# A change to a kernel

A Trainium2 kernel in raw Bass. Each change is traced through the code before it is run; then its result is given, and at the end why.

## The inputs

From the reference program:

~~~python
D_MODEL = 1024
BATCH = 1
SEQ = 256
DEPTH = 1
N_HEADS_A = 8
N_KV_HEADS_A = 2
HEAD_DIM_A = 64
IDX_HEADS = 8
IDX_DIM = 64
TOPK_MAX = 256
Q_BLOCK = 128
CONV_CH = 512
CONV_WIDTH = 31
N_MEM = 256
MEM_HEADS = 4
MEM_HEAD_DIM = 128
N_BRANCHES = 3
N_GROUPS = 4
EXPERTS_PER_GROUP = 8
N_EXPERTS = N_GROUPS * EXPERTS_PER_GROUP
TOP_K_INNER = 2
D_FF_EXPERT = 256
ROPE_THETA = 10000.0
EPS = 1e-6
SPLIT_SIZES = (
    N_HEADS_A * HEAD_DIM_A,
    N_KV_HEADS_A * HEAD_DIM_A,
    N_KV_HEADS_A * HEAD_DIM_A,
    IDX_HEADS * IDX_DIM,
    IDX_DIM,
    IDX_HEADS,
    2 * CONV_CH,
    MEM_HEADS * MEM_HEAD_DIM,
    N_BRANCHES * D_MODEL,
)
IN_COLS = sum(SPLIT_SIZES)
DEPTH_2 = 2
HEAD_DIM = 64
MIX_WIDTH = D_MODEL
ATT_Q_HEADS = (MIX_WIDTH // 2) // HEAD_DIM
ATT_KV_HEADS = 2
ATT_GROUP = ATT_Q_HEADS // ATT_KV_HEADS
ATT_WIDTH = ATT_Q_HEADS * HEAD_DIM
ATT_KV_WIDTH = ATT_KV_HEADS * HEAD_DIM
WINDOW = 128
BLOCK = 128
RWKV_HEADS = (MIX_WIDTH // 4) // HEAD_DIM
N_MOD = 9
def setup_inputs(seed=0):
    out = dict(first_inputs(seed))
    for name, value in second_inputs(seed + 1).items():
        if name != "x":
            out[name + "_2"] = value
    return out
def setup_inputs(seed=0):
    import zlib
    import numpy as np
    out = dict(_drawn_inputs(seed))
    spreads = {}
    factors = {'b_gate': 8.0,
     'ln_b': 4.933,
     'g_mem': 3.443,
     'g_qm': 8.0,
     'g_km': 3.572,
     'b_re': 8.0,
     'att_q_gain_2': 7.604,
     'att_k_gain_2': 7.569,
     'att_sinks_2': 12.271,
     'rwkv_w_w2_2': 8.0,
     'rwkv_a0_2': 3.63,
     'rwkv_a_w2_2': 4.054,
     'rwkv_k_k_2': 2.67,
     'rwkv_gn_w_2': 3.482,
     'rwkv_gn_b_2': 21.868}
    for name, (base, spread) in spreads.items():
        noise = np.random.default_rng([zlib.crc32(name.encode()), seed]).standard_normal(out[name].shape)
        drawn = base * np.exp(spread * noise) if base else spread * noise
        out[name] = __import__('jax').numpy.asarray(drawn.astype(out[name].dtype))
    for name, factor in factors.items():
        out[name] = (out[name] * factor).astype(out[name].dtype)
    return out
~~~

## The kernel

This version passes the check below. Parts that the changes do not touch are left out, as marked.

~~~python
import math
from contextlib import ExitStack
from dataclasses import dataclass
import numpy as np
import concourse.bass as bass
from concourse import mybir
P = 128
D = 1024
KD = D // P
T = 256
NT = T // P
EPS = 1e-6
# ... lines 13 to 28 left out
ADA_COLS = 512
ADA_CHUNKS = 9 * D // ADA_COLS
KB = 256
DECAY_C = math.exp(-0.5)
KK_SHIFT = 24
def _constants():
# ... lines 35 to 66 left out
    parts = dict(eye=eye, ones=ones, small=small, half=half, rot=rot, dup0=dup0, dup1=dup1, cos=cos,
                 sin=sin, causal0=causal0, causal1=causal1, window1=window1, strict=strict, incl=incl,
                 reset=reset, before=(p[:, None] < p[None, :]).astype(np.float32),
                 iota=np.tile(p.astype(np.float32), (P, 1)), **{f"level{n}": v for n, v in enumerate(levels)})
# ... lines 71 to 74 left out
    return np.ascontiguousarray(np.concatenate(list(parts.values()), axis=1)), where
# ... lines 76 to 81 left out
SEMAPHORES = {
# ... lines 83 to 95 left out
    "act_step": "a step of its own chain", "params_more": "parameter columns of block 2, taps and biases", "params": "parameter columns", "c_act": "silu(c)",
    "sq": "four chunks of squares", "rs": "reciprocal norms", "ki_sq": "squares of the index key",
    "qka_sq": "squares of attention queries and key", "qkm_sq": "squares of memory queries and keys",
    "rl_ready": "rectified index logits", "glu_in": "conv value and gate", "att_exp": "exponentials and sums",
    "att_pT": "transposed probabilities", "oa_ready": "sparse attention output", "om_ready": "memory attention output",
    "swa_ready": "window attention output", "ob_ready": "conv branch output", "router_exp": "the router's exponentials",
    "silu_ready": "silu of a gate block", "praw_ready": "RWKV projections", "lora_in": "low-rank inputs",
    "sw_ready": "decay and rate sigmoids", "kk_sq": "squares of the removal key", "att_sq": "squares of q and k",
    "w_ready": "decay products", "sconv_in": "short conv inputs", "m1_ready": "first half of a doubling",
    "r_ready": "a chunk's right-hand side", "yc_sq": "squares of the centred output",
    "kdup_ready": "keys on both partition halves",
    "uhi_ready": "the high part of half of a unit's up weights", "dhi_ready": "that of its down weights",
    "gt_hi": "a step's turned activations, high part (or whole, for a gathered tile)",
    "hg_high": "the high part of a chunk of the gathered h", "y_copied": "half of a group's output, on chip",
# ... lines 110 to 116 stand in the diff
    "rs_used": "the reciprocal norms are used", "ki_normed": "index key, normed", "idx_roped": "index queries and key",
    "qka_normed": "queries and key, normed", "rl_used": "rectified logits are used", "qa_roped": "queries, rotated",
    "ka_roped": "key, rotated", "dsa_mask": "the mask of selected keys", "qkm_normed": "memory queries and keys, normed",
    "conv_y": "convolution output", "att_max": "scaled scores and their maxima", "att_p": "probabilities",
    "yc_ready": "centred output", "yn_ready": "scaled output", "merged": "gated sum of the branches",
    "x_ready": "a chunk of the residual", "x_ready_pe": "the last residual", "router_max": "the groups' maximum",
    "router_top2": "the two best experts' logits", "goh_ready": "each token's group, one-hot",
    "ids_ready": "the groups in the order of work", "perm_ready": "the gathering matrices",
    "cin_ready": "combine weights within a token's group", "cg_ready": "those of the gathered tokens",
    "phi_ready": "the high part of a slab of a split projection", "plo_ready": "and its low part",
    "gut": "a step's hidden activations", "ada_step": "one of eight parts of an adaLN chunk added",
    "ada_ready": "four adaLN columns", "state_ready": "the recurrent state",
    "pm_ready": "token-shifted projections", "kk_raw": "removal key before its norm", "cs_ready": "summed log decays",
    "kk_sum": "its clamped squared norm", "bonus_in": "r k r_k", "rwkv_in": "the recurrence's operands",
    "att_normed": "q and k, normed", "off_ready": "off-diagonal blocks", "solve_ready": "the inverses",
    "u_ready": "a chunk's solution", "y_ready": "the output on chip", "mix_ready": "RWKV output",
    "conv_ready": "short convolution's output",
# ... lines 134 to 140 stand in the diff
    kind: str
    group: int
    x: int
# ... lines 144 to 148 left out
    def split(self):
# ... lines 150 to 203 left out
def build(nc, a, out, dbg=None):
    F = mybir.dt.float32
# ... lines 206 to 211 left out
    with ctx:
        def sb(name, shape):
            return ctx.enter_context(nc.sbuf_tensor(name, shape, F))
        S = {name: ctx.enter_context(nc.semaphore(name)) for name in SEMAPHORES}
# ... lines 216 to 228 left out
        lora_g = sb("lora_g", [P, LAYERS, T])
        c_act = sb("c_act", [P, KD])
        modg = sb("modg", [P, LAYERS * 6, KD])
# ... lines 232 to 237 stand in the diff
        silu_at = nc.sbuf_base
        silu = sb("silu", [P, 2, T])
        gu = sb("gu", [P, 2, T])
# ... lines 241 to 246 left out
        region_at = (nc.sbuf_base + 31) // 32 * 32
        region = sb("region", [P, region_n])
        bank = [ctx.enter_context(nc.psum_tensor(f"bank{i}", [P, 512], F)) for i in range(8)]
        def C(name, lo=0, hi=None):
            at, w = CW[name]
            return const[:, at + lo:at + (w if hi is None else hi)]
# ... lines 253 to 275 left out
        def parts_at(name, shape, offset):
            return nc.alloc_sbuf_tensor_at(name, [P, *shape], FR, offset=offset)
        def over(name, view, shape=(SLAB,)):
            return parts_at(name, shape, region_at + 4 * (view.offset - region[:, 0:1].offset))
        slab_low = [parts_at(f"slab_low{n}", [SLAB], slab_at + 4 * SLAB * n) for n in range(SLOTS)]
        def zone(at, n):
            return region[:, at:at + n]
        def split_zone(name, at, shape):
            return parts_at(name, shape, region_at + 4 * at)
        d_raw = [zone(8 * KB * x, SLAB) for x in range(2)]
        d_low = [split_zone(f"d_low{x}", 8 * KB * x, [SLAB]) for x in range(2)]
        d_hi = [split_zone(f"d_hi{x}", (16 + 8 * x) * KB, [SLAB]) for x in range(2)]
        w_hi = [split_zone(f"w_hi{x}", (32 + 8 * x) * KB, [SLAB]) for x in range(3)]
# ... lines 289 to 300 stand in the diff
        ffn_ada = [zone((72 + 4 * x) * KB, 2 * ADA_COLS) for x in range(4)]
        gT_hi = [parts_at(f"gT_hi{b}", [2, T], silu_at + 4096 * b) for b in range(2)]
        gT_lo = [parts_at(f"gT_lo{b}", [2, T], silu_at + 4096 * b + 2048) for b in range(2)]
        gT_few = [nc.alloc_sbuf_tensor_at(f"gT_few{b}", [P, 2, P], F, offset=silu_at + 4096 * b)
# ... lines 305 to 335 left out
        def col(name, j=0, layer=None):
            tile, at, _ = par_at(name, layer)
            return tile[:, at + j:at + j + 1]
# ... lines 339 to 345 left out
        def route(name, t, n):
            at = ROUTE[name][0]
            return rscratch[:, t, at:at + n]
# ... lines 349 to 396 left out
        UNITS, SLOTS_OF = plan()
# ... lines 398 to 408 left out
        def place(s):
# ... lines 410 to 418 left out
        GROUPS = [(t, h) for t in range(NT) for h in (0, 1, 4, 5)]
        MEM_GROUPS = [(t, h) for t in range(NT) for h in (0, 2)]
# ... lines 421 to 426 left out
        def _(pe):
            w = Seen()
            n_slab = [0]
            def mm(o, lhsT, rhs, start=False):
                return nc.tensor.matmul(o, lhsT, rhs, start=start, stop=True, skip_group_check=True)
            def product(consumer):
                n = len(ring)
                if n >= RING:
                    who, k = ring[n - RING]
                    if who:
                        pe.wait_ge(S["read_by_" + who], k)
                b = n % RING
                ring.append((consumer, sum(r == consumer for r, _ in ring) + 1))
                (for_act if consumer == "act" else for_dve).append(b)
                return bank[b]
# ... lines 442 to 454 left out
            def transpose(o, in_, last=None):
                k = in_.shape[0]
                return nc.tensor.transpose(o, in_, C("eye")[0:k, 0:k])
# ... lines 458 to 461 left out
            def projection(rhs, nblocks, consumer, kc=KD, k=16, first=None, per_slab=None):
                per = per_slab or SLAB // (kc * P)
                here = {}
                def block(b):
# ... lines 466 to 469 left out
                    for j in range(kc):
                        if first and b == 0:
                            pe.wait_ge(S[first], w(first))
# ... lines 473 to 483 left out
            def project_split(blocks, w_hi, x_hi, x_lo, paced=False):
                for b in blocks:
                    if b % 2 == 0:
                        hi, lo = split_slab(b // 2, w_hi)
                    if paced and b == 0:
                        places = [product("act")[:, 0:T] for _ in range(2)]
                        for kc in range(KD):
                            pe.wait_ge(S["h_split"], w("h_split"))
# ... lines 492 to 510 left out
            def norm_sum(kc=KD):
                ps = product("act")
                for j in range(kc):
                    if j % 2 == 0:
                        pe.wait_ge(S["sq"], w("sq"))
                    m = mm(ps[:, 0:T], C("ones"), sq[:, j, :], j == 0)
                m.then_inc(S["for_act"], 1)
            def pair_sum(src, mat="half", consumer="act"):
                ps = product(consumer)
                n = src.shape[-1] if len(src.shape) == 2 else 2 * T
                mm(ps[:, 0:n], C(mat), src, True).then_inc(S["for_" + consumer], 1)
# ... lines 522 to 603 left out
            def bank_free(s, seg):
# ... lines 605 to 610 left out
                elif unit.split:
                    pe.wait_ge(S["gt_lo"], low_steps(old))
# ... lines 613 to 616 left out
            def ada_add(s, add, seg):
# ... lines 618 to 621 left out
                for b in range(4):
                    m = mm(o[:, T + b:T + b + 1], acc[:, b * P:(b + 1) * P], C("ones")[:, 0:1], True)
                summed[s] = n + 1
                return m
            def turn_step(s, add):
                o = place(s)
# ... lines 628 to 632 left out
                m.then_inc(S["tr_done"], 1)
            def ffn_sum(s, add, seg):
                if add is not None:
# ... lines 636 to 646 stand in the diff
                    m.then_inc(S["bank_done"], 1)
            def down_split(unit, first, middle=None, last=False):
                b = unit.u % 2
                pe.wait_ge(S["dlo_ready"], split_units(unit.u))
                pe.wait_ge(S["gt_lo"], low_steps(unit.steps[-1]))
                hi = d_hi[d_hi_of(unit)][:, :].rearrange("p (j d) -> p j d", j=2)
                lo = d_low[b][:, :].rearrange("p (j d) -> p j d", j=2)
                for j in range(2):
                    for d in range(KD):
                        o, c = bank[4 + d // 2][:, (d % 2) * T:(d % 2 + 1) * T], slice(d * P, (d + 1) * P)
                        mm(o, hi[:, j, c], gT_hi[b][:, j, :], first and j == 0 and d % 2 == 0)
# ... lines 658 to 680 left out
            def scatter(i):
                pe.wait_ge(S["y_copied"], 2 * i)
                for d in range(KD):
                    m = mm(bank[4 + d // 2][:, (d % 2) * T:(d % 2 + 1) * T], y_few[:, d * P:(d + 1) * P],
# ... lines 685 to 688 left out
            def down(unit, middle=None):
                if unit.split:
# ... lines 691 to 694 left out
            def moe():
                quiet()
                members = [u for u in UNITS if u.seg == 0]
# ... lines 698 to 709 stand in the diff
                        if kc == 3 and s == unit.steps[-1]:
                            m.then_inc(S["half_mid"], 1)
                        if kc == KD - 1:
                            m.then_inc(S["up_done"], 1)
# ... lines 714 to 720 stand in the diff
                down(members[-1])
                scatter(N_GROUP - 1)
                while len(ring) % RING:
                    ring.append((None, 0))
            def ffn(seg):
# ... lines 726 to 729 left out
                for unit, j, s, pending in SLOTS_OF[seg][:-1]:
# ... lines 731 to 733 left out
                    if s == s0:
                        for kc in range(KD):
                            pe.wait_ge(S["h_split"], w("h_split"))
# ... lines 737 to 806 left out
            mm(ps[:, 0:52], C("ones")[0:1, :], brow[0:1, :], True).then_inc(S["for_act"], 1)
# ... lines 808 to 872 left out
            both = [(own, g) for g in range(len(GROUPS))] + [(mem, g) for g in range(len(MEM_GROUPS))]
            for i in range(len(both) + 2):
# ... lines 875 to 885 left out
                if 1 <= i <= len(both):
                    (_, turn, _), g = both[i - 1]
                    turn(g)
                if i >= 2:
                    (_, _, output), g = both[i - 2]
                    output(g)
            pe.wait_ge(S["om_ready"], w("om_ready"))
            project(B1["om"], KD, "dve", kc=4)
# ... lines 894 to 914 stand in the diff
            for n, (mat, t, c) in enumerate((("ones", 0, 0), ("ones", 1, 0), ("before", 0, 1), ("ones", 0, 2),
# ... lines 916 to 922 stand in the diff
                for n, i in enumerate(group):
                    for t in range(NT):
                        m = transpose(ps[:, n * T + t * P:n * T + (t + 1) * P], perm[:, t, i * P:(i + 1) * P])
                m.then_inc(S["for_act"], 1)
            pe.wait_ge(S["cin_ready"], w("cin_ready"))
            ps = product("dve")
            for i in range(N_GROUP - 1):
                for t in range(NT):
                    m = mm(ps[:, i * 8:(i + 1) * 8], perm[:, t, i * P:(i + 1) * P], route("cin", t, 8),
# ... lines 932 to 934 left out
            for l in range(LAYERS):
                for part in range(2):
# ... lines 937 to 1076 left out
                    parts = [V["o"][:, j, :] for j in range(4)] + [V["yr"][:, j, :] for j in range(2)] \
# ... lines 1078 to 1110 left out
        def _(act):
# ... lines 1112 to 1123 left out
            def read(ins):
                ins.then_inc(S["read_by_act"], 1)
# ... lines 1126 to 1129 left out
            def evac(dst, src_cols=None, func=ACT.Copy, shape=None, **kw):
                ps = take()
                src = ps[:, 0:src_cols or T]
                if shape:
                    src = src.rearrange("p (a b) -> p a b", a=shape)
                read(nc.scalar.activation(dst, src, func, **kw))
            def rsqrt_of(ps_ap, dst, scale, bias, sem=None):
# ... lines 1137 to 1142 left out
                act.wait_ge(S["read_by_act"], w.n["read_by_act"])
# ... lines 1144 to 1147 left out
            def squares(src, dst=None):
                for x in range(0, src.shape[1], 2):
                    nc.scalar.activation(sq[:, x:x + 2, :], src[:, x:x + 2, :], ACT.Square)\
                        .then_inc(S["sq"], 1)
            def norm(glu_next=False, parts=None, shift=None):
                tables(LNEXP)
                for x in range(0, KD, 2):
                    act.wait_ge(S["x_ready"], w("x_ready", 2))
                    nc.scalar.activation(sq[:, x:x + 2, :], xT[:, x:x + 2, :], ACT.Square).then_inc(S["sq"], 1)
                rsqrt_of(take()[:, 0:T], rsB[:, 0:T], 1.0 / D, C("small", 0, 1), "rs")
                if glu_next:
                    split_h(shift=shift)
                else:
                    split_h(parts)
                    split_slab(mix_hi, 2)
            def attention(groups, sc, pr, pT, o, mem=False, sink=None):
# ... lines 1164 to 1178 left out
                def turned(g):
# ... lines 1180 to 1182 left out
                    act.wait_ge(S["read_by_act"], w.n["read_by_act"])
# ... lines 1184 to 1196 left out
            def attend(groups, sc, pr, pT, o, sem, **kw):
                exps, turned, output = attention(groups, sc, pr, pT, o, **kw)
# ... lines 1199 to 1204 left out
                act.wait_ge(S["read_by_act"], w.n["read_by_act"])
                act.sem_inc(S[sem], 1)
            def up_high(h):
# ... lines 1208 to 1212 left out
                nc.scalar.activation(w_hi[h % 3][:, :], slab[slot][:, :], ACT.Copy).then_inc(S["uhi_ready"], 1)
            def down_high(unit):
# ... lines 1215 to 1219 left out
                nc.scalar.activation(d_hi[x][:, :], d_raw[b], ACT.Copy).then_inc(S["dhi_ready"], 1)
            low_slabs = iter(low_used)
            def split_slab(w_hi, k):
                slot, there = next(low_slabs)
                act.wait_ge(S[f"slab{slot}_in"], there)
                nc.scalar.activation(w_hi[k % 3][:, :], slab[slot][:, :], ACT.Copy).then_inc(S["phi_ready"], 1)
            def split_h(h_hi=h_hi, shift=None):
                for j in range(KD):
# ... lines 1228 to 1232 left out
                    ins.then_inc(S["h_high"], 1)
            def silu_of(s):
# ... lines 1235 to 1237 left out
                nc.scalar.activation(act_s, place(s)[:, 0:T], ACT.Silu).then_inc(S["silu_ready"], 1)
            def moe():
                tables(SILU)
                members = [u for u in UNITS if u.seg == 0]
                def turned_high(s):
# ... lines 1243 to 1247 left out
                    src = place(s)[:, 0:T].rearrange("p (a b) -> p a b", a=2)
                    dst = gT_hi[b][:, :, t * P:(t + 1) * P] if unit.split else gT_few[b][:, :, :]
                    nc.scalar.activation(dst, src, ACT.Copy).then_inc(S["gt_hi"], 1)
                def copy_y(i):
                    act.wait_ge(S["down_done"], next(u.u for u in members if u.group == i and u.x == 7) + 1)
                    if i > 1:
                        act.wait_ge(S["scattered"], i - 1)
# ... lines 1255 to 1261 stand in the diff
                for unit, t, s, pending in SLOTS_OF[0]:
                    for x in pending:
                        silu_of(x)
                    if unit is None:
                        tables(LNEXP)
                    if unit is not None and t == 0:
                        up_high(unit.halves[0] + 2)
                        if unit is not members[0] and UNITS[unit.u - 1].split:
# ... lines 1270 to 1278 left out
            def ffn(seg, chained):
# ... lines 1280 to 1282 left out
                def hidden_high(s):
# ... lines 1284 to 1287 left out
                    nc.scalar.activation(gT_hi[b][:, j, :], gu_f[s % 2], ACT.Copy).then_inc(S["gt_hi"], 1)
# ... lines 1289 to 1313 left out
            act.wait_ge(S["read_by_act"], w.n["read_by_act"])
# ... lines 1315 to 1318 left out
            act.wait_ge(S["read_by_act"], w.n["read_by_act"])
# ... lines 1320 to 1325 left out
            act.wait_ge(S["read_by_act"], w.n["read_by_act"])
# ... lines 1327 to 1332 left out
            act.wait_ge(S["read_by_act"], w.n["read_by_act"])
            nc.scalar.activation(sq[:, 0, :], B1["ki"], ACT.Square).then_inc(S["ki_sq"], 1)
# ... lines 1335 to 1341 left out
            act.wait_ge(S["read_by_act"], w.n["read_by_act"])
            act.sem_inc(S["params_more"], 1)
            nc.scalar.activation(sq[:, 1:5, :], B1["qa"], ACT.Square)
            nc.scalar.activation(sq[:, 5, :], B1["ka"], ACT.Square).then_inc(S["qka_sq"], 1)
# ... lines 1346 to 1349 left out
            for g, (t, h) in enumerate(GROUPS):
# ... lines 1351 to 1357 left out
                act.wait_ge(S["read_by_act"], w.n["read_by_act"])
# ... lines 1359 to 1364 left out
            act.wait_ge(S["read_by_act"], w.n["read_by_act"])
# ... lines 1366 to 1373 left out
            act.wait_ge(S["read_by_act"], w.n["read_by_act"])
            nc.scalar.activation(sq[:, 0:4, :], B1["qm"], ACT.Square)
            nc.scalar.activation(sq[:, 4:8, :], B1["km"], ACT.Square).then_inc(S["qkm_sq"], 1)
# ... lines 1377 to 1405 left out
            both = [(own, g) for g in range(len(GROUPS))] + [(mem, g) for g in range(len(MEM_GROUPS))]
            for i in range(len(both) + 2):
# ... lines 1408 to 1410 left out
                if 1 <= i <= len(both):
                    (_, turned, _), g = both[i - 1]
                    turned(g)
                if i >= 2:
                    (_, _, output), g = both[i - 2]
                    output(g)
                if i == len(GROUPS) + 1 or i == len(both) + 1:
                    act.wait_ge(S["read_by_act"], w.n["read_by_act"])
                    act.sem_inc(S["oa_ready" if i == len(GROUPS) + 1 else "om_ready"], 1)
            act.wait_ge(S["merged"], 1)
            norm(glu_next=True)
            act.wait_ge(S["router_max"], w("router_max"))
            for t in range(NT):
                m = nc.scalar.activation(route("ge", t, 4), route("lg", t, 4), ACT.Exp, bias=route("ngmax", t, 1),
                                         accum_out=route("gsum", t, 1))
# ... lines 1426 to 1441 stand in the diff
                shift = lambda s, l=l: (lambda j: ada[:, 72 * l + 3 * s * 8 + j:72 * l + 3 * s * 8 + j + 1])
                norm(glu_next=True, shift=shift(0))
# ... lines 1444 to 1447 left out
                norm(parts=m_hi)
                for b in range(8):
                    evac(V["praw"][:, b, 1:1 + T])
                    if b % 2 and b < 6:
                        split_slab(mix_hi, b // 2 + 3)
                act.wait_ge(S["read_by_act"], w.n["read_by_act"])
# ... lines 1454 to 1470 left out
                act.wait_ge(S["read_by_act"], w.n["read_by_act"])
# ... lines 1472 to 1474 left out
                nc.scalar.activation(sq[:, 0:2, :], V["kk"], ACT.Square).then_inc(S["kk_sq"], 1)
                nc.scalar.activation(sq[:, 2:6, :], V["q"], ACT.Square)
                nc.scalar.activation(sq[:, 6, :], V["k"], ACT.Square).then_inc(S["att_sq"], 1)
# ... lines 1478 to 1499 left out
                act.wait_ge(S["read_by_act"], w.n["read_by_act"])
                act.sem_inc(S["kdup_ready"], 1)
                exps, turned, output = attention(GROUPS, V["sc"], V["pr"], V["pT"], V["o"], sink=l)
                for lev in range(6):
                    for g in range(2):
                        evac(V["M1"][:, g, :], 512)
                        act.wait_ge(S["read_by_act"], w.n["read_by_act"])
# ... lines 1507 to 1512 left out
                    if SHORT_FIRST + lev < 6:
                        evac(short[SHORT_FIRST + lev])
                        if SHORT_FIRST + lev == 5:
                            act.wait_ge(S["read_by_act"], w.n["read_by_act"])
                            act.sem_inc(S["sconv_in"], 1)
                for c4 in range(4):
                    evac(V["R"], T)
                    act.wait_ge(S["read_by_act"], w.n["read_by_act"])
# ... lines 1521 to 1527 left out
                act.wait_ge(S["read_by_act"], w.n["read_by_act"])
                act.sem_inc(S["swa_ready"], 1)
                act.wait_ge(S["yc_ready"], w("yc_ready"))
                nc.scalar.activation(sq[:, 0:2, :], V["W"], ACT.Square).then_inc(S["yc_sq"], 1)
                rsqrt_of(take()[:, 0:512], rsB[:, 0:512], 1.0 / 64, C("small", 1, 2), "rs")
                act.wait_ge(S["mix_ready"], l + 1)
                first = next(u for u in UNITS if u.seg == 2 + 2 * l)
# ... lines 1535 to 1541 left out
            act.wait_ge(S["read_by_act"], w.n["read_by_act"])
# ... lines 1543 to 1547 left out
        def _(dve):
# ... lines 1549 to 1557 left out
            def step(ins):
                ins.then_inc(S["dve_step"], 1)
                w("dve_step")
# ... lines 1561 to 1565 left out
            def norm(src, gain, dst, sem="hn", bias=None, split=False, hi=h_hi, lo=h_lo):
                dve.wait_ge(S["rs"], w("rs"))
                for j in range(KD + 3):
                    if j < KD:
                        ins = V_.scalar_tensor_tensor(dst[:, j, :], src[:, j, :], gain(j), rsB[:, 0:T],
                                                      ALU.mult, ALU.mult)
                        if bias is None:
                            ins.then_inc(S[sem], 1)
                        else:
                            step(ins)
                    if bias is not None and 1 <= j <= KD:
                        later(1 if j < KD else 0)
                        V_.tensor_scalar(dst[:, j - 1, :], dst[:, j - 1, :], bias(j - 1), None, ALU.add)\
                            .then_inc(S[sem], 1)
                    if j == KD:
                        dve.wait_ge(S[sem], w(sem, KD))
                        dve.sem_inc(S["rs_used"], 1)
                    if split and j >= 3:
# ... lines 1584 to 1589 stand in the diff
                    if j < KD:
                        V_.scalar_tensor_tensor(hT[:, j, :], xT[:, j, :], gain(j), rsB[:, 0:T], ALU.mult, ALU.mult)\
                            .then_inc(S["hn"], 1)
# ... lines 1593 to 1595 left out
                    if j >= 2:
                        dve.wait_ge(S["h_high"], w("h_high"))
                        V_.scalar_tensor_tensor(h_lo[:, j - 2, :], hT[:, j - 2, :], shift(j - 2),
                                                h_hi[:, j - 2, :].bitcast(F), ALU.add, ALU.subtract)\
                            .then_inc(S["h_split"], 1)
# ... lines 1601 to 1672 left out
            def ada_piece(seg, p):
# ... lines 1674 to 1677 left out
                for k in range(2):
                    kc, part = 2 * q + k, places[r][:, k * ADA_COLS:(k + 1) * ADA_COLS]
# ... lines 1680 to 1695 left out
            def add_output(seg, gate, name, k):
                for x in range(4):
# ... lines 1698 to 1706 left out
                    for d in (2 * x, 2 * x + 1):
                        V_.scalar_tensor_tensor(xT[:, d, :], bank[4 + x][:, (d % 2) * T:(d % 2 + 1) * T], gate(d),
                                                xT[:, d, :], ALU.mult, ALU.add).then_inc(S["x_ready"], 1)
                dve.wait_ge(S["x_ready"], w("x_ready", KD))
            def moe():
                members = [u for u in UNITS if u.seg == 0]
                def hidden(s):
# ... lines 1714 to 1720 left out
                    V_.scalar_tensor_tensor(gu_s, act_s, c, place(s)[:, T:2 * T], ALU.mult, ALU.mult)\
                        .then_inc(S["gut"], 1)
                def turned_low(s):
                    unit = unit_of(s)
                    if not unit.split:
# ... lines 1726 to 1729 left out
                    V_.tensor_tensor(gT_lo[b][:, :, cols], place(s)[:, 0:T].rearrange("p (a b) -> p a b", a=2),
                                     gT_hi[b][:, :, cols].bitcast(F), ALU.subtract).then_inc(S["gt_lo"], 1)
                def copy_y(i):
                    dve.wait_ge(S["down_done"], next(u.u for u in members if u.group == i and u.x == 7) + 1)
                    if i > 1:
# ... lines 1735 to 1743 stand in the diff
                    use, add = ada_slot(0, s)
                    for x in pending:
                        hidden(x)
                    if unit is not None and t == 0:
                        up_low(unit.halves[0] + 2)
                        if unit is not members[0] and UNITS[unit.u - 1].split:
# ... lines 1750 to 1763 left out
            def ffn(seg, gate, chained, mixer=None):
                members = [u for u in UNITS if u.seg == seg]
                s0 = members[0].steps[0]
                def hidden(s):
                    dve.wait_ge(S["silu_ready"], s + 1)
                    if s - 2 >= s0:
                        dve.wait_ge(S["gt_lo"], low_steps(s - 2))
                    V_.tensor_tensor(gu_f[s % 2], act_s, place(s)[:, T:2 * T], ALU.mult).then_inc(S["gut"], 1)
                def hidden_low(s):
# ... lines 1773 to 1775 left out
                    V_.tensor_tensor(gT_lo[b][:, j, :], gu_f[s % 2], gT_hi[b][:, j, :].bitcast(F), ALU.subtract)\
                        .then_inc(S["gt_lo"], 1)
# ... lines 1778 to 1803 left out
            def modulation(l, parts):
                at = 72 * l
                dve.wait_ge(S["ada_ready"], ada_before(1 + 2 * l if 0 in parts else 2 + 2 * l))
# ... lines 1807 to 1905 left out
            both = [(own, g) for g in range(len(GROUPS))] + [(mem, g) for g in range(len(MEM_GROUPS))]
# ... lines 1907 to 1918 left out
            def residual(gate):
                for d in range(KD):
                    ps = take()
                    if gate is None:
                        read(V_.tensor_tensor(xT[:, d, :], xT[:, d, :], ps[:, 0:T], ALU.add))
                    else:
                        read(V_.scalar_tensor_tensor(xT[:, d, :], ps[:, 0:T], gate(d), xT[:, d, :],
                                                     ALU.mult, ALU.add))
# ... lines 1927 to 1937 stand in the diff
            iota44 = b3(iota4, NT)
            ps = take()
            read(V_.tensor_tensor(route2("lg", 36), ps[:, 0:128].rearrange("p (a b) -> p a b", a=2)[:, :, 0:36],
                                  b3(bbc[:, 0:36], NT), ALU.add))
            link(V_.tensor_copy(route2("gpad", 4), route2("lg", 4)))
            for t in range(NT):
                step(V_.max(route("g8", t, 8), route("gpad", t, 16)))
# ... lines 1945 to 1948 left out
            for t in range(NT):
                step(V_.match_replace(route("gpad", t, 16), route("list1", t, 8), route("gpad", t, 16), TAKEN1))
# ... lines 1951 to 1953 left out
            for t in range(NT):
                lg = route("lg", t, 36)[:, 4:36].rearrange("p (g e) -> p g e", g=N_GROUP)
# ... lines 1956 to 1961 stand in the diff
                                  ALU.mult))
            later()
# ... lines 1964 to 1974 left out
            step(V_.tensor_reduce(route2("place", 1), route2("place4", 4), AX, ALU.add))
            link(V_.tensor_reduce(route2("gid", 1), route2("gid4", 4), AX, ALU.add))
            link(V_.tensor_scalar(route2("far", 1), route2("gid", 1), g0, None, ALU.subtract))
            link(V_.tensor_scalar(route2("wrap", 1), route2("far", 1), 0.0, 4.0, ALU.is_lt, ALU.mult))
            link(V_.tensor_tensor(route2("far", 1), route2("far", 1), route2("wrap", 1), ALU.add))
# ... lines 1980 to 1989 stand in the diff
            later()
            for t in range(NT):
                step(V_.max(route("e8", t, 8), route("ein", t, 8)))
# ... lines 1993 to 1997 left out
            for t in range(NT):
                step(V_.match_replace(route("ein", t, 8), route("list1", t, 8), route("ein", t, 8), TAKEN1))
            later()
            for t in range(NT):
                step(V_.match_replace(route("ein", t, 8), route("list2", t, 8), route("ein", t, 8), TAKEN2))
# ... lines 2003 to 2017 left out
            for l in range(LAYERS):
# ... lines 2019 to 2168 left out
                first = next(u for u in UNITS if u.seg == 2 + 2 * l)
# ... lines 2170 to 2177 left out
        def _(sp):
# ... lines 2179 to 2219 left out
            def ada_loads(unit):
                first = next(u for u in UNITS if u.seg == unit.seg)
# ... lines 2222 to 2225 left out
                for r in range(UNITS[unit.u - 1].steps[0] - s0 + 1, unit.steps[0] - s0 + 1):
                    for p in ada_slot(unit.seg, r)[0]:
                        if p == 0 and unit.seg == 0:
                            sp.wait_ge(S["tok_ready"], w("tok_ready"))
# ... lines 2230 to 2266 left out
            def source(unit, which):
# ... lines 2268 to 2270 left out
                part = "w_ffn1" if unit.seg % 2 else "w_ffn2"
# ... lines 2272 to 2283 left out
        def _(pool):
# ... lines 2285 to 2288 left out
            def split_slabs(n, w_hi):
                for k in range(n):
                    slot, _ = next(low_slabs)
                    pool.wait_ge(S["phi_ready"], w("phi_ready"))
                    nc.gpsimd.tensor_tensor(slab_low[slot][:, :], slab[slot][:, :], w_hi[k % 3][:, :].bitcast(F),
                                            ALU.subtract).then_inc(S["plo_ready"], 1)
# ... lines 2295 to 2333 left out
~~~

## The check

Each version is built for the chip and then run in the instruction-level simulator with its race detector on. The run must end, and the outputs must be finite and agree with the reference within bounds. A version can fail by a data race, a semaphore race, a deadlock, NaN or inf, wrong values, a read of memory that it has not written, or a refusal by the build. The simulator fills memory that was never written with NaN and refuses most reads of bytes that still belong to an earlier tile. The race detector takes semaphore waits and drains, with what follows from them, as order. Queue order serves between TensorE's matmuls and transposes, except in the row-tile case below; on another engine it does not order a compute instruction's write after an earlier compute instruction's read, whatever the distance. It also counts as data races, when nothing orders them, two engines on one PSUM bank and 32-partition quadrant, reads included; two matmuls from different row tiles of one tiling mode into one bank and quadrant; and two Pool instructions in which different Q7 cores both read or both write the same 16 partitions, the cores being counted from each operand's start partition. A wait on an engine's compute instruction covers its earlier compute instructions. Most reads of SBUF or PSUM bytes last written under another tensor's name are refused, padding included.

## Change 1, to the kernel above

~~~diff
--- before.py
+++ after.py
@@ -110,7 +110,7 @@
     "tok_ready": "h by tokens",
     "h_high": "the high part of a chunk of the normalised residual",
     "ulo_ready": "the low part of half of a unit's up weights", "dlo_ready": "that of its down weights",
-    "gt_lo": "a step's turned activations, low part", "hg_split": "both parts of a chunk of the gathered h",
+    "gt_lo": "a step's turned activations, low part", "hg_low": "both parts of a chunk of the gathered h",
     "h_split": "both parts of a chunk of the normalised residual",
     "dve_step": "a step of its own chains", "hn": "a chunk of the normalised residual",
     "memh": "a chunk of the normalised memory", "memh_all": "all of it, its source is free",
@@ -134,7 +134,7 @@
 }
 SHORT_FIRST, OUT_EARLY = 2, 4
 FFN_UNITS = 11
-GATHER_BANKS = 6
+GATHER_PLACES = 3
 STAGE1_SLABS, MIX_SLABS = 0, 6
 @dataclass
 class Unit:
@@ -232,6 +232,7 @@
         xT = sb("xT", [P, KD, T])
         hT_at = nc.sbuf_base
         hT = sb("hT", [P, KD, T])
+        sq_at = nc.sbuf_base
         sq = sb("sq", [P, KD, T])
         lnt = sb("lnt", [P, 512])
         rsB = sb("rsB", [P, 512])
@@ -289,12 +290,13 @@
         h_hi, h_lo = split_zone("h_hi", 56 * KB, [KD, T]), split_zone("h_lo", 64 * KB, [KD, T])
         GS = (N_GROUP - 1) * P
         perm = zone(24 * KB, NT * GS).rearrange("p (t s) -> p t s", t=NT)
+        perm_r = split_zone("perm_r", 24 * KB, [NT, GS])
         elog = zone(27 * KB, NT * N_EXP).rearrange("p (t e) -> p t e", t=NT)
         second = zone(27 * KB + NT * N_EXP, NT * PER_GROUP).rearrange("p (t e) -> p t e", t=NT)
         permT = zone(28 * KB, (N_GROUP - 1) * T).rearrange("p (i t) -> p i t", i=N_GROUP - 1)
         hg_hi, hg_lo = split_zone("hg_hi", 76 * KB, [KD, GS]), split_zone("hg_lo", 88 * KB, [KD, GS])
-        htok = sq[:, :, :].rearrange("p a b -> p (a b)").rearrange("p (t d) -> p t d", t=NT)
-        y_few = htok[:, 1, :]
+        htok_hi, htok_lo = parts_at("htok_hi", [NT, D], sq_at), split_zone("htok_lo", 48 * KB, [NT, D])
+        y_few = sq[:, 4:8, :].rearrange("p a b -> p (a b)")
         moe_acc = [zone((72 + 2 * x) * KB, ADA_COLS) for x in range(2)]
         ffn_acc = [zone((88 + 2 * x) * KB, ADA_COLS) for x in range(2)]
         moe_ada = [hT[:, 4 * x:4 * x + 4, :].rearrange("p a b -> p (a b)") for x in range(2)]
@@ -636,11 +638,13 @@
                     pe.wait_ge(S["gut"], s + 1)
                     ada_add(s, add, seg).then_inc(S["ada_sum"], 1)
             def gather(kc):
-                ps = bank[2 + kc % GATHER_BANKS]
-                if kc >= GATHER_BANKS:
-                    pe.wait_ge(S["hg_split"], kc - GATHER_BANKS + 1)
-                for t in range(NT):
-                    m = mm(ps[:, 0:GS], htok[:, t, kc * P:(kc + 1) * P], perm[:, t, :], t == 0)
+                x = 2 + 2 * (kc % GATHER_PLACES)
+                if kc >= GATHER_PLACES:
+                    pe.wait_ge(S["hg_high"], kc - GATHER_PLACES + 1)
+                    pe.wait_ge(S["hg_low"], kc - GATHER_PLACES + 1)
+                for ps, src in ((bank[x], htok_hi), (bank[x + 1], htok_lo)):
+                    for t in range(NT):
+                        m = mm(ps[:, 0:GS], src[:, t, kc * P:(kc + 1) * P], perm_r[:, t, :], t == 0)
                 m.then_inc(S["for_gather"], 1)
             def bank_signal(m, d):
                 if d % 2 and d < KD - 1:
@@ -698,12 +702,12 @@
                 pe.wait_ge(S["tok_ready"], w("tok_ready"))
                 for kc in range(KD):
                     gather(kc)
-                pe.wait_ge(S["h_split"], w("h_split", KD))
                 for unit, t, s, pending in SLOTS_OF[0][:-1]:
                     if t == 0:
                         slabs_of(unit)
                         if unit.kind == "few" and unit.group == 1 and unit.x == 0:
-                            pe.wait_ge(S["hg_split"], KD)
+                            pe.wait_ge(S["hg_high"], KD)
+                            pe.wait_ge(S["hg_low"], KD)
                     bank_free(s, 0)
                     for kc in range(KD):
                         m = up_mm(unit, t, s, kc)
@@ -714,7 +718,8 @@
                         if kc == 3 and pending:
                             turn_step(s - 1, ada_slot(0, s)[1])
                     if unit is members[0] and t == 0:
-                        pe.wait_ge(S["hg_split"], KD)
+                        pe.wait_ge(S["hg_high"], KD)
+                        pe.wait_ge(S["hg_low"], KD)
                     if s == unit.steps[-1] and unit is not members[0]:
                         last = (lambda: turn_step(s, ada_slot(0, s + 1)[1])) if unit is members[-1] else None
                         down(UNITS[unit.u - 1], last)
@@ -894,21 +899,21 @@
             pe.wait_ge(S["merged"], w("merged"))
             project(B1["merged"], 8, "dve")
             norm_sum()
-            for i in range(KD):
+            ps = product("dve")
+            for kc in range(KD):
                 pe.wait_ge(S["hn"], w("hn"))
-            ps = product("dve")
-            for t in range(NT):
-                for kc in range(KD):
+                for t in range(NT):
                     m = mm(ps[:, t * 64:t * 64 + 36], hT[:, kc, t * P:(t + 1) * P], router[:, kc, :],
                            t == 0 and kc == 0)
             m.then_inc(S["for_dve"], 1)
-            def to_tokens(t):
+            def to_tokens(src, t):
                 for x in range(2):
                     ps = product("act")
                     for j in range(4):
-                        m = transpose(ps[:, j * P:(j + 1) * P], hT[:, 4 * x + j, t * P:(t + 1) * P])
+                        m = transpose(ps[:, j * P:(j + 1) * P], src[:, 4 * x + j, t * P:(t + 1) * P].bitcast(F))
                     m.then_inc(S["for_act"], 1)
-            to_tokens(0)
+            pe.wait_ge(S["h_high"], w("h_high", KD))
+            to_tokens(h_hi, 0)
             pe.wait_ge(S["goh_ready"], w("goh_ready"))
             ps = product("dve")
             goh = [route("goh", t, N_GROUP) for t in range(NT)]
@@ -916,7 +921,10 @@
                                              ("before", 1, 2))):
                 m = mm(ps[:, 4 * c:4 * c + 4], C(mat), goh[t], n == 0)
             m.then_inc(S["for_dve"], 1)
-            to_tokens(1)
+            to_tokens(h_hi, 1)
+            pe.wait_ge(S["h_split"], w("h_split", KD))
+            for t in range(NT):
+                to_tokens(h_lo, t)
             pe.wait_ge(S["perm_ready"], w("perm_ready"))
             for group in ((0, 1), (2,)):
                 ps = product("act")
@@ -1255,7 +1263,7 @@
                     nc.scalar.activation(y_few[:, 0:512], bank[2][:, :], ACT.Copy).then_inc(S["y_copied"], 1)
                 for kc in range(KD):
                     act.wait_ge(S["for_gather"], kc + 1)
-                    nc.scalar.activation(hg_hi[:, kc, :], bank[2 + kc % GATHER_BANKS][:, 0:GS], ACT.Copy)\
+                    nc.scalar.activation(hg_hi[:, kc, :], bank[2 + 2 * (kc % GATHER_PLACES)][:, 0:GS], ACT.Copy)\
                         .then_inc(S["hg_high"], 1)
                     if kc in (3, 7):
                         up_high(kc // 4)
@@ -1426,16 +1434,19 @@
             m.then_inc(S["router_exp"], 1)
             for t in range(NT):
                 for x in range(2):
-                    evac(htok[:, t, x * 512:(x + 1) * 512], 512)
+                    evac(htok_hi[:, t, x * 512:(x + 1) * 512], 512)
             act.wait_ge(S["router_top2"], w("router_top2"))
             for t in range(NT):
                 m = nc.scalar.activation(route("e21", t, 1), route("e8", t, 8)[:, 1:2], ACT.Exp,
                                          bias=route("nv1", t, 1))
             m.then_inc(S["router_exp"], 1)
+            for t in range(NT):
+                for x in range(2):
+                    evac(htok_lo[:, t, x * 512:(x + 1) * 512], 512)
+            act.wait_ge(S["read_by_act"], w.n["read_by_act"])
+            act.sem_inc(S["tok_ready"], 1)
             evac(permT[:, 0:2, :].rearrange("p i t -> p (i t)"), 512)
             evac(permT[:, 2, :])
-            act.wait_ge(S["read_by_act"], w.n["read_by_act"])
-            act.sem_inc(S["tok_ready"], 1)
             moe()
             for l in range(LAYERS):
                 V = B2
@@ -1584,6 +1595,11 @@
                         dve.wait_ge(S["h_high"], w("h_high"))
                         V_.tensor_tensor(lo[:, j - 3, :], hT[:, j - 3, :], hi[:, j - 3, :].bitcast(F),
                                          ALU.subtract).then_inc(S["h_split"], 1)
+            def router_low(first, end):
+                for j in range(first, end):
+                    dve.wait_ge(S["h_high"], w("h_high"))
+                    V_.tensor_tensor(h_lo[:, j, :], hT[:, j, :], h_hi[:, j, :].bitcast(F), ALU.subtract)\
+                        .then_inc(S["h_split"], 1)
             def norm_dense(gain, shift):
                 dve.wait_ge(S["rs"], w("rs"))
                 for j in range(KD + 2):
@@ -1735,9 +1751,9 @@
                         dve.wait_ge(S["scattered"], i - 1)
                     V_.tensor_copy(y_few[:, 512:1024], bank[3][:, :]).then_inc(S["y_copied"], 1)
                 for kc in range(KD):
-                    dve.wait_ge(S["hg_high"], kc + 1)
-                    V_.tensor_tensor(hg_lo[:, kc, :], bank[2 + kc % GATHER_BANKS][:, 0:GS],
-                                     hg_hi[:, kc, :].bitcast(F), ALU.subtract).then_inc(S["hg_split"], 1)
+                    dve.wait_ge(S["for_gather"], kc + 1)
+                    V_.tensor_copy(hg_lo[:, kc, :], bank[3 + 2 * (kc % GATHER_PLACES)][:, 0:GS])\
+                        .then_inc(S["hg_low"], 1)
                     if kc in (3, 7):
                         up_low(kc // 4)
                 for unit, t, s, pending in SLOTS_OF[0]:
@@ -1927,11 +1943,12 @@
                     dve.sem_inc(S["x_ready"], 1)
                 w("x_ready", KD)
             residual(None)
-            norm(xT, lambda j: col("g_ffn", j), hT, split=True)
             for nm, n in (("gpad", 16), ("list1", 8), ("list2", 8)):
                 step(V_.memset(route2(nm, n), PAD))
             step(V_.memset(cpad, PAD))
             link(V_.memset(clist, PAD))
+            norm(xT, lambda j: col("g_ffn", j), hT)
+            router_low(0, 1)
             def wide(v, n):
                 return v.to_broadcast([P, NT, n])
             iota4 = C("iota", 0, N_GROUP)
@@ -1956,6 +1973,7 @@
                 goh = route("goh", t, 4).unsqueeze(2).to_broadcast([P, N_GROUP, PER_GROUP])
                 step(V_.tensor_tensor(elog[:, t, :].rearrange("p (g e) -> p g e", g=N_GROUP), lg, goh, ALU.mult))
             step(V_.tensor_tensor(route2("gid4", 4), route2("goh", 4), iota44, ALU.mult))
+            router_low(1, 5)
             ps = take()
             step(V_.tensor_copy(cpad[:, 0:4], ps[:, 0:4]))
             read(V_.tensor_tensor(route2("place4", 4), ps[:, 4:12].rearrange("p (a b) -> p a b", a=2), route2("goh", 4),
@@ -1980,10 +1998,11 @@
             link(V_.tensor_tensor(route2("dsel", 4), iota44, wide(route2("far", 1), 4), ALU.is_equal))
             for t in range(NT):
                 for i in range(N_GROUP - 1):
-                    step(V_.tensor_scalar(perm[:, t, i * P:(i + 1) * P], C("iota"), route("place", t, 1),
+                    step(V_.tensor_scalar(perm_r[:, t, i * P:(i + 1) * P], C("iota"), route("place", t, 1),
                                           route("dsel", t, 4)[:, i + 1:i + 2], ALU.is_equal, ALU.mult))
             later()
             dve.sem_inc(S["perm_ready"], 1)
+            router_low(5, KD)
             for t in range(NT):
                 step(V_.tensor_reduce(route("ein", t, 8), elog[:, t, :].rearrange("p (g e) -> p e g", g=N_GROUP),
                                       AX, ALU.add))
~~~

### Trace

1. Hunks in order.
 - Semaphore `hg_split` becomes `hg_low`.
 - `GATHER_BANKS` 6 becomes `GATHER_PLACES` 3 (pairs of PSUM banks).
 - `sq_at` is recorded.
 - New names: `perm_r` (`split_zone` at 24*KB), `htok_hi` over `sq`, `htok_lo` at 48*KB. `y_few` becomes `sq[:, 4:8]`.
 - `gather` does four matmuls into banks x and x+1.
 - PE `moe` drops its `h_split` wait and waits on `hg_high` and `hg_low` in two places.
 - The PE router loop turns kc-outer. `to_tokens` takes a source, waits on `h_high` and `h_split`, and runs four times.
 - ACT copies hi banks, adds four `htok_lo` evacuations, and signals `tok_ready` before the `permT` evacuations.
 - DVE gains `router_low`, called for 0..1, 1..5 and 5..8. Its gather part is now a `tensor_copy`. The memsets precede `norm`, and `perm_r` is written instead of `perm`.

2. Gather banks. x = 2 + 2*(kc % 3): kc=0 uses 2,3; kc=1 uses 4,5; kc=2 uses 6,7; kc=3 uses 2,3 again. At kc=3 the PE waits for `hg_high` >= 1 and `hg_low` >= 1; at kc=7 (banks 4,5, last used by kc=4) it waits for 5 of each, meaning kc 0..4 are read out. ACT reads `bank[2 + 2 * (kc % GATHER_PLACES)]` and DVE `bank[3 + ...]`, both after `for_gather` kc+1, which rides on the second bank's last matmul. The two readers are in different banks, so no bank is shared. Each bank's group starts with t == 0 and takes 384 fp32, under 512. Closed by the two waits in `gather`.

3. Is the removed `pe.wait_ge(S["h_split"], w("h_split", KD))` in `moe` still covered? The same count is now taken before the `h_lo` transposes, earlier on the same queue. `router_low` increments it 1 + 4 + 3 = 8 = KD times. The counter advances by KD once, as before.

4. Can the new order deadlock? DVE order: `norm` (8 `hn`), `router_low(0, 1)`, router chain, `goh`, `router_low(1, 5)`, take counts, `perm_ready`, `router_low(5, 8)`, expert maxima. ACT: `norm(glu_next=True)` runs `split_h`, which raises `h_high` from `hn` alone, then the group exponentials, four `htok_hi` evacuations, the `router_top2` wait, four `htok_lo` evacuations.
 PE: router product, `h_high` 8, hi turn 0, `goh_ready`, counts, hi turn 1, `h_split` 8, lo turns, `perm_ready`. The DVE count product does not stand behind the lo turns, and `router_top2` needs no lo turn. The order of PE products for ACT (4 hi, 4 lo, 2 permT) equals the evacuation order. No cycle appears in the printed lines; RING itself is left out, but the ACT and DVE consumers ahead of each product can all advance.

5. `htok_lo` lies at 48..56 KB (2*1024 words = 8*KB), exactly where `w_hi[2]` lies (32+16). Can `up_high(2)` overwrite it during the gather? ACT issues half 2 only in the slot loop, after `act.wait_ge(S["for_gather"], kc + 1)` for kc = 7, so every PE read of `htok_lo` has completed. Halves 0 and 1 use 32..48 KB. What occupied 48 KB before the evacuations depends on left-out layouts.

6. `htok_hi` over `sq`: the PE reads it only under that name, after ACT wrote it all. `y_few`, a view of `sq`, is written by `copy_y` before `scatter` reads it. That write must follow the gather's reads: ACT passed `for_gather` 8, and DVE did too. The name order is write before read in both.

7. `tok_ready` moves ahead of `permT`. The added `read_by_act` wait covers eight evacuations. It lets SP load into `hT` (`moe_ada`). `hT` readers are the PE router matmuls and `router_low` on DVE; the lo transposes waited for `h_split` 8, and their completion reaches ACT, so those reads are over. `scatter` reads `permT` after `y_copied` 2*i, which needs ACT's later increments and so covers ACT's earlier evacuations.

8. Operands of the gather: `htok_hi`/`htok_lo` and `perm_r` are all made by `parts_at`, thus dtype FR on both sides. The one-hot values 0 and 1 are exact in any split. `to_tokens` uses `.bitcast(F)`, keeping the names `h_hi` and `h_lo` that ACT and DVE wrote, and matches the identity's F.

9. Names of the gathering matrix. `perm` is `zone(24 * KB, ...)`, a view of `region`; `perm_r` is a separately allocated tensor on the same bytes: 2*384 words = 3072 bytes per partition. DVE now writes only `perm_r[:, t, i * P:(i + 1) * P]` (t = 0,1; i = 0,1,2), then `dve.sem_inc(S["perm_ready"], 1)`. Who still reads `perm`?
 The diff changes the reader in `gather` to `perm_r`. Two PE readers remain unchanged: after `pe.wait_ge(S["perm_ready"], ...)`, `m = transpose(ps[:, n * T + t * P:...], perm[:, t, i * P:(i + 1) * P])`, and the combine-weights product `mm(ps[:, i * 8:(i + 1) * 8], perm[:, t, i * P:(i + 1) * P], route("cin", t, 8), ...`.

10. Does anything rewrite those bytes under `region` between? The `perm_ready` wait puts the DVE write just before the transposes; the printed lines show no copy back to `perm`. First trip: n=0, i=0, t=0 reads `region` words 24*256 .. 24*256+127, last written as `perm_r`. The check refuses most reads of bytes last written under another tensor's name. Other overlays take care here: `h_hi[...].bitcast(F)` keeps one name, and `d_low` over `d_raw` is a write over the old name. This read differs from those, since it names `region` for bytes belonging to `perm_r`.

11. Remaining places. The memsets use `step`/`link` as before, merely earlier. `elog` at 27*KB starts where `perm_r` ends (24*KB + 768 words), so no spill.

12. Ranking: the ordering, banks and counts close on the printed lines. The stale-name reads of `perm` happen on every schedule, well before any output, and nothing printed restores the name. The forecast is a refused read of memory belonging to another tensor.

Verdict before the run: it reads memory that it has not written, or goes out of bounds (chance of passing: 7 in 100).

### Result

The version read memory that it had not written, or went out of bounds.

~~~text
RuntimeError: Attempt to read data for sbuf tensor region (id: 36) accessed memory that's potentially conflicting with
  - perm_r_64 (line 278, 
~~~

## Trying a fix

Steps 9 and 10 found this fault. The message's `region` (id: 36) is the tensor that the view `perm` names in the two unchanged readers; its `perm_r_64` (line 278, where the text is cut) is `perm_r`, made in `parts_at`. Rebuilding `perm` from `perm_r` mends both.

~~~diff
--- before.py
+++ after.py
@@ -290,6 +290,6 @@
         h_hi, h_lo = split_zone("h_hi", 56 * KB, [KD, T]), split_zone("h_lo", 64 * KB, [KD, T])
         GS = (N_GROUP - 1) * P
-        perm = zone(24 * KB, NT * GS).rearrange("p (t s) -> p t s", t=NT)
         perm_r = split_zone("perm_r", 24 * KB, [NT, GS])
+        perm = perm_r[:, :, :].bitcast(F)
         elog = zone(27 * KB, NT * N_EXP).rearrange("p (t e) -> p t e", t=NT)
         second = zone(27 * KB + NT * N_EXP, NT * PER_GROUP).rearrange("p (t e) -> p t e", t=NT)
~~~

The transposes and the combine-weights product now read through `perm_r`, as `DVE` wrote it, and still see dtype `F`, matching the identity and `route("cin", t, 8)`. Shape, address and waits are unchanged, and 0 and 1 survive rounding. The new risk is slicing a view after its bitcast, where printed lines bitcast a slice. A second fault could hide behind this one: the earlier occupants of `htok_lo` at 48 KB rest on left-out lines. A pass is more likely than not. Chance of passing: 84 in 100.

The patched version passed the check.

The run confirms that one name for writer and readers suffices. The patch only quiets the check: shape, address, waits and values are as before, and the program does the same; it was not run on a chip. Nothing of the change is given up, and both printed readers of `perm` are covered. Slicing a view after its bitcast built and ran. The earlier owner of 48 KB, left open by the forecast, caused no failure in this check.

## Why change 1 failed

The deciding rule comes from the check: most reads of bytes last written under another tensor's name are refused. Before change 1, the writer and the readers all used `perm` inside `region`, and that shared name protected these lines.

Only the checker objects: the address `region_at + 4 * at` is the same, the `perm_ready` wait orders write before read, and the entries are 0 or 1. No chip run of the failing version is shown.

The trace in hindsight. The forecast was right, and steps 9 and 10 decided it.

Two steps misspeak. Step 1 gives the `h_high` and `h_split` waits to `to_tokens`, but they stand in the code before its calls. Step 7's "The added `read_by_act` wait" is a moved one: the diff removes the same two lines after the `permT` evacuations and places them ahead, so of the ten evacuations it now covers eight, as the step counts.

Steps 4, 5 and 7 rest partly on left-out lines: RING and `split_h`, the earlier owner of 48*KB, and the `hT` reads inside `split_h`, which step 7's list of `hT` readers leaves out. The patched version keeps these orders and passed in the simulator, which settles them for the check only. The trace named no second fault.

To carry over. When a writer moves from a view of one tensor to a separately allocated tensor over the same bytes, list every reader of the old view and check that each one that still reads what this writer wrote was moved to the new tensor's name, not only the reader the change was made for.
